# A change to a kernel

A Trainium2 kernel in raw Bass. Each change is traced through the code before it is run; then its result is given, and at the end why.

## The inputs

From the reference program:

~~~python
D_MODEL = 1024
BATCH = 1
SEQ = 2048
DEPTH = 1
DEC_BATCH = 8
DEC_SEQ = 8
PAST_LEN = 4096
PAGE_SIZE = 128
HEAD_DIM = 64
H_A = 4
H_B = 6
H_C = 6
D_A = H_A * HEAD_DIM
D_B = H_B * HEAD_DIM
D_C = H_C * HEAD_DIM
D_MIX = D_A + D_B + D_C
D_FF = 4 * D_MODEL
DILATIONS = ((128, 1), (512, 4), (2048, 16))
MAX_WINDOW = 2048
BLK = 128
MLSTM_CHUNK = 128
RMS_EPS = 1e-6
SB_BIAS_INIT = -8.0
PROJ_SIZES = (D_A, D_A, D_A, D_A, H_A, H_A, D_B, D_B, D_B, D_C, D_C, D_C)
PROJ_COLS = sum(PROJ_SIZES)
kernel_name = 'hymba_mlstm_dilated_stickbreaking_step'
_drawn_inputs = setup_inputs
def setup_inputs(seed: int = 0) -> dict:
    key = jax.random.key(seed)
    ks = jax.random.split(key, 24)
    nrm = jax.random.normal
    n_pages = PAST_LEN // PAGE_SIZE
    n_phys = (DEC_BATCH * n_pages * 5) // 4
    wb = min(MAX_WINDOW, PAST_LEN)
    page_table = jax.random.permutation(ks[9], n_phys)[:DEC_BATCH * n_pages]
    page_table = page_table.reshape(DEC_BATCH, n_pages).astype(jnp.int32)
    return {
        'x_prompt': nrm(ks[0], (BATCH, SEQ, D_MODEL), jnp.float32),
        'x_sample': nrm(ks[1], (DEC_BATCH, DEC_SEQ, D_MODEL), jnp.float32),
        'state_mlstm_c': 0.1 * nrm(ks[2], (DEPTH, DEC_BATCH, H_A, HEAD_DIM, HEAD_DIM), jnp.float32),
        'state_mlstm_n': 0.5 * nrm(ks[3], (DEPTH, DEC_BATCH, H_A, HEAD_DIM), jnp.float32),
        'state_mlstm_m': 0.5 * nrm(ks[4], (DEPTH, DEC_BATCH, H_A), jnp.float32),
        'cache_win_k': nrm(ks[5], (DEPTH, DEC_BATCH, wb, H_B, HEAD_DIM), jnp.float32),
        'cache_win_v': nrm(ks[6], (DEPTH, DEC_BATCH, wb, H_B, HEAD_DIM), jnp.float32),
        'cache_sb_k': nrm(ks[7], (DEPTH, n_phys, PAGE_SIZE, H_C, HEAD_DIM), jnp.float32),
        'cache_sb_v': nrm(ks[8], (DEPTH, n_phys, PAGE_SIZE, H_C, HEAD_DIM), jnp.float32),
        'page_table': page_table,
        'w_in': nrm(ks[10], (DEPTH, D_MODEL, PROJ_COLS), jnp.float32) * D_MODEL ** -0.5,
        'b_igate': 0.1 * nrm(ks[11], (DEPTH, H_A), jnp.float32),
        'b_fgate': 3.0 + 0.1 * nrm(ks[12], (DEPTH, H_A), jnp.float32),
        'b_sb': SB_BIAS_INIT + 0.1 * nrm(ks[21], (DEPTH, H_C), jnp.float32),
        'g_mlstm': 1.0 + 0.05 * nrm(ks[13], (DEPTH, D_A), jnp.float32),
        'w_out': nrm(ks[14], (DEPTH, D_MIX, D_MODEL), jnp.float32) * D_MIX ** -0.5,
        'g_pre_mix': 1.0 + 0.05 * nrm(ks[15], (DEPTH, D_MODEL), jnp.float32),
        'g_post_mix': 1.0 + 0.05 * nrm(ks[16], (DEPTH, D_MODEL), jnp.float32),
        'g_pre_mlp': 1.0 + 0.05 * nrm(ks[17], (DEPTH, D_MODEL), jnp.float32),
        'g_post_mlp': 1.0 + 0.05 * nrm(ks[18], (DEPTH, D_MODEL), jnp.float32),
        'w_up': nrm(ks[19], (DEPTH, D_MODEL, D_FF), jnp.float32) * D_MODEL ** -0.5,
        'w_down': nrm(ks[20], (DEPTH, D_FF, D_MODEL), jnp.float32) * D_FF ** -0.5,
    }
def setup_inputs(seed=0):
    import zlib
    import numpy as np
    out = dict(_drawn_inputs(seed))
    spreads = {}
    factors = {'b_sb': 8.0}
    for name, (base, spread) in spreads.items():
        noise = np.random.default_rng([zlib.crc32(name.encode()), seed]).standard_normal(out[name].shape)
        drawn = base * np.exp(spread * noise) if base else spread * noise
        out[name] = __import__('jax').numpy.asarray(drawn.astype(out[name].dtype))
    for name, factor in factors.items():
        out[name] = (out[name] * factor).astype(out[name].dtype)
    return out
~~~

## The kernel

This version passes the check below. Parts that the changes do not touch are left out, as marked.

~~~python
from contextlib import ExitStack
import concourse.bass as bass
from concourse import mybir
F32 = mybir.dt.float32
F32R = mybir.dt.float32r
I32 = mybir.dt.int32
ALU = mybir.AluOpType
ACT = mybir.ActivationFunctionType
AX = mybir.AxisListType
P = 128
D = 1024
KD = D // P
# ... lines 13 to 17 left out
DB, DT = 8, 8
# ... lines 19 to 23 left out
PAGES, PAGE = 32, 128
# ... lines 25 to 35 left out
NATC = QC
# ... lines 37 to 46 stand in the diff
        n = 4
        for x in shape[1:]:
            n *= x
        tile = self.nc.alloc_sbuf_tensor_at(f"{self.phase}_{name}", shape, dt, offset=place[0])
        place[0] += -(-n // 32) * 32
        assert place[0] <= place[1]
        return tile
    def ps(self, name, shape):
        return self.ctx.enter_context(self.nc.psum_tensor(f"{self.phase}_{name}", shape, F32))
    def sem(self, name):
        self.sems.append(self.nc.alloc_semaphore(f"{self.phase}_{name}"))
        return self.sems[-1]
    def clear(self):
# ... lines 60 to 69 left out
def project_phase(nc, A, S, O, F):
    TILES = NT + 1
    WIDE = 3 * NC
    with ExitStack() as ctx:
        m = Mem(nc, ctx, "p1")
        WH, WL, first_free = [None, None], [None, None], []
# ... lines 76 to 80 left out
        WS = [m.sb(f"WS{i}", [P, WIDE]) for i in range(2)]
        g_pre = m.sb("g_pre", [P, KD])
        ident = m.sb("ident", [P, P])
        X = [m.sb(f"X{i}", [P, D]) for i in range(2)]
# ... lines 85 to 87 left out
        PT = [m.sb(f"PT{i}", [P, WIDE]) for i in range(2)]
# ... lines 89 to 183 left out
        consts = m.sem("consts")
        x_in = [m.sem(f"x_in{i}") for i in range(2)]
        h_in = [m.sem(f"h_in{i}") for i in range(3)]
        h_out = [m.sem(f"h_out{i}") for i in range(3)]
# ... lines 188 to 190 left out
        wl_ok = m.sem("wl_ok")
        turned = m.sem("turned")
# ... lines 193 to 203 left out
        RAW = PT + WS
# ... lines 205 to 300 left out
        def _(sp):
            sp.dma_start(g_pre[:, :], A["g_pre_mix"].rearrange("(k p) -> p k", p=P), allow_slow_non_contiguous=True).then_inc(g_in, 16)
            def weights(p, k):
                a, e = PASSES[p][0][0], PASSES[p][2][1]
                w = (p - 1) * KD + k
                if w >= 2:
                    sp.wait_ge(wl_ok, KD + w - 1)
                sp.dma_start(WS[k % 2][:, 0:e - a], A["w_in"][k * P:(k + 1) * P, a:e]).then_inc(ws_in[k % 2], 16)
# ... lines 309 to 523 left out
        def _(dve):
            dve.wait_ge(g_in, 16)
            def weights(p, k):
                n = PASSES[p][2][1] - PASSES[p][0][0]
                dve.wait_ge(wh_ok, (p - 1) * KD + k + 1)
                dve.scalar_tensor_tensor(out=WL[p % 2][:, k, 0:n], in0=WS[k % 2][:, 0:n], scalar=g_pre[:, k:k + 1],
                                         in1=WH[p % 2][:, k, 0:n].bitcast(F32), op0=ALU.mult, op1=ALU.subtract).then_inc(wl_ok, 1)
# ... lines 531 to 551 left out
            def gates(step):
# ... lines 553 to 576 left out
                if step == 4:
                    dve.wait_ge(pre_p, 3)
                    top = pre_ps[:, 2 * P:2 * P + CH4].rearrange("p (c h) -> p c h", h=HA)
# ... lines 580 to 829 left out
            ins.then_inc(tail, 1)
# ... lines 831 to 837 stand in the diff
        self.Q, self.K, self.bsb = m.at("Q", [P, SEQ], place), m.at("K", [P, SEQ], place), m.at("bsb", [P, HC], place)
        self.first_in = [m.sem(f"first_in{i}") for i in range(4)]
        self.b_in = m.sem("b_in")
    def load(self, eng, S, q):
        cols = slice(q * self.CH, (q + 1) * self.CH)
        eng.dma_start(self.Q[:, cols], S["qkT"][GC, :, cols]).then_inc(self.first_in[q], 16)
        eng.dma_start(self.K[:, cols], S["qkT"][GC + 3, :, cols]).then_inc(self.first_in[q], 16)
def stick_prompt_phase(nc, A, S, O, F):
    CH, QT_ = 512, 4
# ... lines 847 to 864 left out
    opening = [v for v in range(N) if v % QT_ == 0 and diagonal(v)]
# ... lines 866 to 871 stand in the diff
        PR = [m.sb(f"PR{i}", [P, QT_, 2, CH + 1]) for i in range(2)]
        W = [m.sb(f"W{i}", [P, QT_, 2, CH]) for i in range(NW)]
        T = [m.sb(f"T{i}", [P, CH]) for i in range(NT_)]
        m.sb("apart", [P, (F.last - nc.sbuf_base + 3) // 4])
        G = [m.sb(f"G{i}", [P, CH]) for i in range(NR)]
        R = [m.sb(f"R{i}", [P, CH + 1]) for i in range(NR)]
# ... lines 878 to 887 left out
        consts = m.sem("consts")
# ... lines 889 to 905 left out
        def turned(eng, v, h):
# ... lines 907 to 911 left out
        def _(pool):
# ... lines 913 to 922 left out
            def weights(s, h):
                (x, i), u, w = steps[s], 2 * s + h, width(s)
                pool.wait_ge(p_ok, u + 1)
                pool.wait_ge(g_ok, u + 1)
                if x >= NW:
                    pool.wait_ge(t_ok, 2 * QT_ * (x - NW + 1))
                pool.tensor_tensor(W[x % NW][:, i, h, 0:w], G[u % NR][:, 0:w], PR[x % 2][:, i, h, 1:w + 1], ALU.mult).then_inc(w_ok, 1)
# ... lines 930 to 933 left out
        def _(sp):
# ... lines 935 to 938 left out
            def load(g):
                i = g % 2
                if g >= 2:
                    sp.wait_ge(av_ok, opening[4 * (g - 1)])
                sp.dma_start(Q[i][:, :], S["qkT"][g + GC:g + GC + 1, :, 0:SEQ].rearrange("a p t -> p (a t)")).then_inc(qkv_in[i], 16)
                sp.dma_start(K[i][:, :], S["qkT"][g + GC + 3:g + GC + 4, :, 0:SEQ].rearrange("a p t -> p (a t)")).then_inc(qkv_in[i], 16)
                sp.dma_start(V[i][:, :, :], O["p_sv"][:, g * P:(g + 1) * P].rearrange("(b p) n -> p b n", p=P)).then_inc(qkv_in[i], 16)
# ... lines 946 to 1081 left out
def dilated_prompt_phase(nc, A, S, O, T):
# ... lines 1083 to 1114 left out
    def pieces(b, u):
# ... lines 1116 to 1131 left out
    with ExitStack() as ctx:
        m = Mem(nc, ctx, "pb")
        Q = [m.sb(f"Q{i}", [P, SEQ]) for i in range(3)]
        K = [m.sb(f"K{i}", [P, SEQ]) for i in range(3)]
# ... lines 1136 to 1152 left out
        consts = m.sem("consts")
# ... lines 1154 to 1293 left out
        def _(act):
            act.preload_act_table_set("natural_log_exp_and_others")
            def weights(j):
                b, us = pair(j)
                x = EX[j % NE]
                act.wait_ge(sub_ok, j + 1)
                w = [width(b, u) for u in us]
                if w[0] == w[1]:
                    ins = act.activation(x[:, :, 0:w[0]], x[:, :, 0:w[0]], ACT.Exp, scale=SCALE)
                else:
                    act.activation(x[:, 0, 0:w[0]], x[:, 0, 0:w[0]], ACT.Exp, scale=SCALE)
                    ins = act.activation(x[:, 1, 0:w[1]], x[:, 1, 0:w[1]], ACT.Exp, scale=SCALE)
                ins.then_inc(e_ok, 1)
            def high(h, i):
                c = slice(i * 512, (i + 1) * 512)
                if h == 0:
                    act.wait_ge(first_in[i], 64)
                elif i == 0:
                    act.wait_ge(qk_in[h % 3], 64 * (h // 3 + (h % 3 > 0)))
                    if h >= 2:
                        act.wait_ge(sa_ok, upto(h - 2, CY - 1))
                act.activation(QH[h % 2][:, c], Q[h % 3][:, c], ACT.Copy)
                act.activation(KH[h % 2][:, c], K[h % 3][:, c], ACT.Copy).then_inc(h_ok, 1)
# ... lines 1317 to 1462 left out
# ... lines 1463 to 1469 stand in the diff
        self.QT = m.at("QT", [P, 2, NS], place)
        self.KZ = m.at("KZ", [P, 2, 2, NS], place)
        self.C0 = m.at("C0", [HD + 1, DB, HA, HD], place)
        self.VX = m.at("VX", [NS, HA, HD + 1], place)
# ... lines 1474 to 1484 left out
    def load(self, eng, A, S):
# ... lines 1486 to 1538 left out
class CachedWindow:
    NK, TL = 3, 10
    def __init__(self, nc, ctx):
        m = Mem(nc, ctx, "cw")
        self.K = [m.sb(f"K{i}", [P, self.TL, NB]) for i in range(self.NK)]
        self.V = [m.sb(f"V{i}", [P, self.TL, NB]) for i in range(self.NK)]
        self.k_in = [m.sem(f"k_in{i}") for i in range(self.NK)]
        self.v_in = [m.sem(f"v_in{i}") for i in range(self.NK)]
    def load(self, eng, b, dst, src, landed):
        i, seq = b % self.NK, src[b, :, :]
        far = seq[0:1536, :].rearrange("(n r) c -> n r c", r=16)[:, 0:8, :]
        eng.dma_start(dst[i][:, 0:4, :], far[0:64].rearrange("n (a j) c -> n a (j c)", a=2)).then_inc(landed[i], 16)
        eng.dma_start(dst[i][:, 4:6, :], far[64:96].rearrange("n (a j) c -> n a (j c)", a=4)).then_inc(landed[i], 16)
        eng.dma_start(dst[i][:, 6:self.TL, :], seq[1536:WIN, :].rearrange("(p j) c -> p j c", j=4)).then_inc(landed[i], 16)
def mlstm_sample_phase(nc, A, S, O, W, T):
# ... lines 1554 to 1559 stand in the diff
        f, nf, ig, lf, bb, aa, am, gg, ng, m1, dn, sq, rs = (
            m.sb(x, [NS, HA]) for x in ("f", "nf", "ig", "lf", "bb", "aa", "am", "gg", "ng", "m1", "dn", "sq", "rs"))
# ... lines 1562 to 1583 left out
        turned, ct_ok, qm_ok, vx_ok = m.sem("turned"), m.sem("ct_ok"), m.sem("qm_ok"), m.sem("vx_ok")
# ... lines 1585 to 1797 left out
class PagedCache:
    NP, NG, EARLY = 8, 4, 3
    def __init__(self, nc, ctx, W, pages):
        m = Mem(nc, ctx, "pg")
        self.nc, self.last_page = nc, pages - 1
        self.table = m.sb("table", [1, DB * PAGES], I32)
        self.K = [W.K[2], W.K[0], W.K[1]]
        self.V = [W.V[2], W.V[0], W.V[1]]
        self.t_in = m.sem("t_in")
        self.k_in = [m.sem(f"k_in{i}") for i in range(self.NG)]
        self.v_in = [m.sem(f"v_in{i}") for i in range(self.NG)]
# ... lines 1809 to 1812 left out
    def load(self, eng, dst, src, landed, pages, q):
        for r in range(self.NP):
            eng.dma_start(dst[q][:, r, :], src[bass.ds(pages[self.NP - 1 - r], 1), :, :].rearrange("a p c -> p (a c)")).then_inc(landed[q], 16)
# ... lines 1816 to 1830 left out
def dilated_sample_phase(nc, A, S, O, W, G):
    PAIRS, HT_, TL, HW = 3, 2 * DT, W.TL, 32
    R, KEYS = PAIRS * HW, TL * P
    COLS_ = KEYS + DT
# ... lines 1835 to 1837 left out
    NK, FA, FV = W.NK, (NBANK + 1) // 2, NBANK // 2
    with ExitStack() as ctx:
        m = Mem(nc, ctx, "sd")
        K, V, k_in, v_in = W.K, W.V, W.k_in, W.v_in
# ... lines 1842 to 1847 left out
        Z = [m.sb(f"Z{i}", [R, COLS_]) for i in range(2)]
        PT = [m.sb(f"PT{i}", [P, TL + 1, R]) for i in range(2)]
# ... lines 1850 to 2067 left out
def stick_sample_phase(nc, A, S, O, G):
    NP, PAIRS, HT_ = G.NP, 3, 2 * DT
    NG, C = PAGES // NP, PAIRS * HT_
    N, HW = DB * NG, 32
    BANKS = 3
    FROM_ACT = (0, 2, 4)
    with ExitStack() as ctx:
# ... lines 2075 to 2087 left out
        E = m.sb("E", [P, NP, C])
        L = [m.sb(f"L{i}", [P, NP, C]) for i in range(2)]
        SL = [m.sb(f"SL{i}", [P, NP + 1, C]) for i in range(2)]
        AR = m.sb("AR", [P, NP, C])
        T = [m.sb(f"T{i}", [P, NP, PAIRS, HW]) for i in range(2)]
        SI = m.sb("SI", [P, DB, C])
# ... lines 2094 to 2108 left out
        consts = m.sem("consts")
# ... lines 2110 to 2194 left out
        def _(act):
# ... lines 2196 to 2206 left out
            def weights(n):
                act.wait_ge(ar_ok, n + 1)
                if n == 0:
                    act.wait_ge(pad_ok, 1)
                act.activation(T[n % 2][:, :, :, 0:HT_], AR[:, :, :].rearrange("p r (g c) -> p r g c", g=PAIRS), ACT.Exp).then_inc(a_ok, 1)
# ... lines 2212 to 2242 left out
        def _(dve):
# ... lines 2244 to 2304 left out
            for n in range(N):
# ... lines 2306 to 2319 left out
                src = SI[:, b, :] if q == 0 else SL[1 - s][:, NP, :]
# ... lines 2321 to 2342 left out
        def _(pe):
# ... lines 2344 to 2437 left out
            cumulate(N - 1)
# ... lines 2439 to 2447 stand in the diff
        g_post = m.sb("g_post", [P, D])
# ... lines 2449 to 2451 left out
        Y = [m.sb(f"Y{i}", [P, KD, P]) for i in range(2)]
# ... lines 2453 to 2464 stand in the diff
        wh_ok = m.sem("wh_ok")
        wl_ok = m.sem("wl_ok")
        g_in = m.sem("g_in")
        consts = m.sem("consts")
# ... lines 2469 to 2473 left out
        sq_ok = m.sem("sq_ok")
# ... lines 2475 to 2477 left out
        x1_ok = m.sem("x1_ok")
        xn_ok = m.sem("xn_ok")
        turned = m.sem("turned")
        h_ok = m.sem("h_ok")
        x1_out = [m.sem(f"x1_out{i}") for i in range(2)]
        h_out = [m.sem(f"h_out{i}") for i in range(2)]
# ... lines 2484 to 2486 left out
        def _(sp):
# ... lines 2488 to 2491 left out
            def load(t):
                s, cols = t % 2, slice(t * P, t * P + P)
                if t >= 2:
                    sp.wait_ge(yl_ok, t - 1)
                sp.dma_start(Y[s][:, :, :], S["yT"][:, :, cols].rearrange("g p t -> p g t")).then_inc(y_in[s], 16)
# ... lines 2497 to 2514 left out
            for t in range(TILES):
                s = t % 2
                if t + 2 < TILES:
                    load(t + 2)
                    load_x(t + 2)
                sp.wait_ge(x1_ok, t + 1)
# ... lines 2521 to 2526 stand in the diff
        @block.gpsimd
        def _(pool):
# ... lines 2529 to 2533 left out
            def high(t):
                s = t % 2
                pool.wait_ge(y_in[s], 16 * (t // 2 + 1))
                if t >= 2:
                    pool.wait_ge(z_ok, t - 1)
# ... lines 2539 to 2544 stand in the diff
            for k in range(KD):
                act.wait_ge(w_in[k % 4], 16 * (k // 4 + 1))
                act.activation(WH[:, k, :], W[k % 4][:, :], ACT.Copy).then_inc(wh_ok, 1)
# ... lines 2548 to 2560 stand in the diff
                s = t % 2
                dve.wait_ge(yh_ok, t + 1)
                dve.tensor_tensor(YL[s][:, :, :], Y[s][:, :, :], YH[s][:, :, :].bitcast(F32), ALU.subtract).then_inc(yl_ok, 1)
            low(0)
            for k in range(KD):
                dve.wait_ge(wh_ok, k + 1)
                dve.tensor_tensor(WL[:, k, :], W[k % 4][:, :], WH[:, k, :].bitcast(F32), ALU.subtract).then_inc(wl_ok, 1)
            low(1)
            dve.wait_ge(g_in, 32)
            for t in range(TILES):
                s = t % 2
# ... lines 2572 to 2586 stand in the diff
                dve.tensor_scalar(XN[s][:, :], X1[s][:, :], st[s][:, 5:6], None, ALU.mult).then_inc(xn_ok, 1)
                dve.wait_ge(turned, t + 1)
                if t >= 2:
                    dve.wait_ge(h_out[s], 16 * (t // 2))
# ... lines 2591 to 2595 left out
        def _(pe):
# ... lines 2597 to 2611 left out
            def turn(t):
# ... lines 2613 to 2616 left out
                for k in range(KD):
                    ins = pe.transpose(HP[:, k // 4, (k % 4) * P:(k % 4 + 1) * P], XN[s][:, k * P:(k + 1) * P], ident[:, :])
                ins.then_inc(turned, 1)
            project(0)
            for t in range(TILES):
# ... lines 2622 to 2640 stand in the diff
        for g in range(NG):
# ... lines 2642 to 2666 left out
    for q in range(TQ):
        u, i = divmod(2 + 3 * q, 7)
# ... lines 2669 to 2681 stand in the diff
        WL = [m.sb(f"WL{i}", [P, 4, P], F32R) for i in range(RW)]
        UH = [m.sb(f"UH{i}", [P, 2, CH], F32R) for i in range(3)]
        UL = [m.sb(f"UL{i}", [P, 2, CH], F32R) for i in range(3)]
        V = m.sb("V", [P, H])
# ... lines 2686 to 2698 stand in the diff
        tt_ok = m.sem("tt_ok")
        th_ok = m.sem("th_ok")
        tl_ok = m.sem("tl_ok")
        sc_ok = m.sem("sc_ok")
        wh_ok = m.sem("wh_ok")
        wl_ok = m.sem("wl_ok")
# ... lines 2705 to 2715 left out
        turned = m.sem("turned")
        sq_ok = m.sem("sq_ok")
# ... lines 2718 to 2723 left out
        def up_bank(i):
            return UP[i // 2][:, i % 2, 0:H]
# ... lines 2726 to 2729 left out
        def piece(c, kk, b):
            if c == 0:
                return acc[:, kk + 4 * (b // 2), b % 2 * H:(b % 2 + 1) * H]
            return RAW[kk % 2][:, b, :]
        def x_tile(c, q):
            if c < NCH - 1:
                return RAW[0][:, :, :].rearrange("p a n -> p (a n)")[:, 0:D]
            if q < 4:
                return WU[q // 2][:, 4 * (q % 2):4 * (q % 2) + 4, :].rearrange("p k n -> p (k n)")
            return SC[:, 2 * (q - 4):2 * (q - 4) + 2, :, :].rearrange("p s k n -> p (s k n)")
# ... lines 2740 to 2746 stand in the diff
            kind, c, x, i = units[w]
# ... lines 2748 to 2767 left out
        def _(sp):
            def up(u):
                c, p = divmod(u, PAIRS)
                if u >= 2:
                    c0, p0 = divmod(u - 2, PAIRS)
                    sp.wait_ge(wl_ok, block(c0, p0, "A22") + 1)
                    sp.wait_ge(sc_ok, 4 * (u - 1))
                sp.dma_start(WU[u % 2][:, :, :], A["w_up"][:, 2 * p * P:(2 * p + 2) * P].rearrange("(k p) n -> p k n", p=P)).then_inc(wu_in[u % 2], 16)
            def down(d):
                c, r = divmod(d, NG * KD)
                g, j = divmod(r, KD)
                if d >= RB:
                    c0, r0 = divmod(d - RB, NG * KD)
                    sp.wait_ge(wl_ok, number["D", c0, r0 // KD, r0 % KD] + 1)
                sp.dma_start(WD[d % RB][:, :, :], A["w_down"][4 * g * P:(4 * g + 4) * P, j * P:(j + 1) * P].rearrange("(f p) n -> p f n", p=P)).then_inc(wd_in[d % RB], 16)
            def load_h(c, kk, landed):
                for half in range(2):
                    if c == 0:
                        to = acc[:, kk + 4 * half, :]
                    else:
                        to = RAW[kk % 2][:, 2 * half:2 * half + 2, :].rearrange("p a n -> p (a n)")
                    sp.dma_start(to, S["hT"][kk + 4 * half:kk + 4 * half + 1, :, c * CH:(c + 1) * CH].rearrange("a p t -> p (a t)")).then_inc(landed, 16)
            def load_x(c, q):
                rows = rows_of(c, q)
                sp.dma_start(x_tile(c, q)[0:rows, :], S["x1"][c * CH + q * P:c * CH + q * P + rows, :]).then_inc(x_in, 16)
# ... lines 2793 to 2807 stand in the diff
                        d = down_block(c, x, i) + RB
                        if d < NCH * NG * KD:
# ... lines 2810 to 2816 stand in the diff
                            q = turn_at[x, i - 2] if (x, i - 2) in turn_at else turn_at[x - 1, i + 5]
# ... lines 2818 to 2828 left out
            sp.wait_ge(wl_ok, number["U", NCH - 1, PAIRS - 1, 6] + 1)
# ... lines 2830 to 2835 left out
        def _(pool):
            pool.memset(eps[:, :], EPS).then_inc(consts, 1)
            pool.memset(ident[:, :], 0.0).then_inc(consts, 1)
            pool.wait_ge(consts, 2)
# ... lines 2840 to 2851 stand in the diff
                    if e == 1:
                        pool.wait_ge(tt_ok, t + 1)
# ... lines 2854 to 2860 stand in the diff
                    for kk in range(4):
                        tokens(c + 1, kk)
# ... lines 2863 to 2869 stand in the diff
                for dst, src in (("s_wk", "cache_win_k"), ("s_wv", "cache_win_v")):
                    to = O[dst][b:b + 1, j * rows:(j + 1) * rows, :].rearrange("b (a w) c -> (b a) (w c)", w=5)
                    of = A[src][b:b + 1, j * rows + DT:(j + 1) * rows + DT, :].rearrange("b (a w) c -> (b a) (w c)", w=5)
                    act.dma_start(to, of).then_inc(moved, 16)
            def high(w):
                if w >= len(units):
                    return
                if w >= RW:
                    act.wait_ge(mm_ok, w - RW + 1)
# ... lines 2879 to 2894 stand in the diff
                t = C[2 * f + n][:, :]
                i = hidden_count(u, k)
                if k == 1:
# ... lines 2898 to 2900 left out
                    act.activation(t, up_bank(0), ACT.Relu).then_inc(r_ok, 1)
# ... lines 2902 to 2905 left out
                act.activation(t, t, ACT.Square).then_inc(s_ok, 1)
# ... lines 2907 to 2910 left out
                act.activation(UH[u % 3][:, f, n * H:(n + 1) * H], t, ACT.Copy).then_inc(uh_ok, 1)
            def keep(c, p):
# ... lines 2913 to 2915 left out
                act.activation(V[:, :], up_bank(0), ACT.Copy).then_inc(p1_ok, 1)
            def first_sum(c, g, j, n):
                i = ((c * NG + g) * KD + j) * 2 + n
                if n == 0:
                    act.wait_ge(dn_ok, i // 2 + 1)
# ... lines 2921 to 2927 stand in the diff
            def square(c, q):
                t, rows = c * TQ + q, rows_of(c, q)
                act.wait_ge(turned, t + 1)
                if t:
                    act.wait_ge(y_ok, t)
# ... lines 2933 to 2945 stand in the diff
                    w = number[kind, c, x, i]
                    high(w + AHEAD)
# ... lines 2948 to 2977 left out
        def _(dve):
            def sums(c, p, names):
# ... lines 2980 to 2984 left out
                for name, x, y, op in (("S1", a["A21"], a["A22"], ALU.add), ("S3", a["A11"], a["A21"], ALU.subtract),
# ... lines 2986 to 2988 left out
                    if u:
                        dve.wait_ge(wl_ok, block(*divmod(u - 1, PAIRS), name) + 1)
# ... lines 2991 to 2995 left out
            def low(w):
                if w >= len(units):
                    return
# ... lines 2999 to 3009 stand in the diff
                dve.wait_ge(uh_ok, hidden_count(u, k))
                cols = slice(n * H, (n + 1) * H)
                dve.tensor_tensor(UL[u % 3][:, f, cols], C[2 * f + n][:, :], UH[u % 3][:, f, cols].bitcast(F32), ALU.subtract).then_inc(ul_ok, 1)
            def combine(c, p, i):
                u = pair(c, p)
                dve.wait_ge(mm_ok, number["U", c, p, i] + 1)
                if i == 1:
                    dve.wait_ge(p1_ok, u + 1)
                    dve.tensor_tensor(V[:, :], up_bank(1), V[:, :], ALU.add).then_inc(v_ok, 1)
# ... lines 3019 to 3028 left out
            def later_sum(c, g, j, n):
# ... lines 3030 to 3036 left out
                dve.tensor_tensor(a, down_bank(i), a, ALU.add).then_inc(ev_v, 1)
            def finish(c, q):
# ... lines 3039 to 3045 left out
# ... lines 3046 to 3057 stand in the diff
                for i in range(7 if kind == "U" else KD):
                    w = number[kind, c, x, i]
                    low(w + AHEAD)
# ... lines 3061 to 3086 left out
        def _(pe):
            def product(out, hi, lo, rhi, rlo, first, last):
                pe.matmul(out, hi, rhi, start=first, stop=False, skip_group_check=True)
                pe.matmul(out, hi, rlo, start=False, stop=False, skip_group_check=True)
                return pe.matmul(out, lo, rhi, start=False, stop=last, skip_group_check=True)
            def up(c, p, i):
# ... lines 3093 to 3105 left out
                    pe.wait_ge(v_ok, 2 * u + 2)
# ... lines 3107 to 3115 stand in the diff
                w = number["D", c, g, j]
                pe.wait_ge(wl_ok, w + 1)
                if j == 0:
                    pe.wait_ge(ul_ok, 4 * (pair(c, GRP * g + GRP - 1) + 1))
                for n in range(2):
# ... lines 3121 to 3125 left out
                    for f in range(4):
                        s = pair(c, GRP * g + f // 2) % 3
                        cols = slice(n * H, (n + 1) * H)
                        ins = product(down_bank(i), WH[w % RW][:, f, :], WL[w % RW][:, f, :], UH[s][:, f % 2, cols], UL[s][:, f % 2, cols],
                                      f == 0, f == 3)
# ... lines 3131 to 3136 stand in the diff
                    pe.wait_ge(zn_ok, t - back + 1)
                out = turned_tile(c, q)
# ... lines 3139 to 3145 stand in the diff
                        up(c, x, i)
# ... lines 3147 to 3152 left out
def build(nc, A, O):
    S = {name: nc.dram_tensor(f"scratch_{name}", shape, F32).ap() for name, shape in (
        ("nat", (TP, NATC)),
        ("xh", (NT + 1, P, D)),
        ("xl", (NT + 1, P, D)),
        ("qkT", (GROUPS, P, TP)),
        ("bm", (HB, 3, SEQ)),
# ... lines 3160 to 3163 left out
    with ExitStack() as ctx:
        F = FirstPair(nc, ctx)
        project_phase(nc, A, S, O, F)
        stick_prompt_phase(nc, A, S, O, F)
    with ExitStack() as ctx:
        with ExitStack() as inner:
            T = SampleState(nc, inner)
            dilated_prompt_phase(nc, A, S, O, T)
            W = CachedWindow(nc, ctx)
            mlstm_sample_phase(nc, A, S, O, W, T)
# ... lines 3174 to 3181 stand in the diff
        ("cache_win_k", "cache_win_k", (DB, WIN, NB)), ("cache_win_v", "cache_win_v", (DB, WIN, NB)),
# ... lines 3183 to 3196 left out
def kernel(**inputs):
# ... lines 3198 to 3201 left out
    arrays, A, O = {}, {}, {}
# ... lines 3203 to 3207 left out
    for name, shape, _ in _OUTS:
        O[name] = nc.dram_tensor(f"out_{name}", shape, F32, kind="ExternalOutput").ap()
# ... lines 3210 to 3212 left out
~~~

## The check

Each version is built for the chip and then run in the instruction-level simulator with its race detector on. The run must end, and the outputs must be finite and agree with the reference within bounds. A version can fail by a data race, a semaphore race, a deadlock, NaN or inf, wrong values, a read of memory that it has not written, or a refusal by the build. The simulator fills memory that was never written with NaN and refuses most reads of bytes that still belong to an earlier tile. The race detector takes semaphore waits and drains, with what follows from them, as order. Queue order serves between TensorE's matmuls and transposes, except in the row-tile case below; on another engine it does not order a compute instruction's write after an earlier compute instruction's read, whatever the distance. It also counts as data races, when nothing orders them, two engines on one PSUM bank and 32-partition quadrant, reads included; two matmuls from different row tiles of one tiling mode into one bank and quadrant; and two Pool instructions in which different Q7 cores both read or both write the same 16 partitions, the cores being counted from each operand's start partition. A wait on an engine's compute instruction covers its earlier compute instructions. Most reads of SBUF or PSUM bytes last written under another tensor's name are refused, padding included.

## Change 1, to the kernel above

~~~diff
--- before.py
+++ after.py
@@ -37,10 +37,13 @@
 GA, GC, GB = 0, 4, 10
 GROUPS = 16
 class Mem:
-    def __init__(self, nc, ctx, phase):
+    def __init__(self, nc, ctx, phase, kept=False):
         self.nc, self.ctx, self.phase = nc, ctx, phase
         self.sems = []
-        ctx.callback(self.clear)
+        if not kept:
+            ctx.callback(self.clear)
+    def adopt(self, other):
+        self.sems.extend(other.sems)
     def sb(self, name, shape, dt=F32):
         return self.ctx.enter_context(self.nc.sbuf_tensor(f"{self.phase}_{name}", shape, dt))
     def at(self, name, shape, place, dt=F32):
@@ -831,7 +834,7 @@
 class FirstPair:
     CH = 512
     def __init__(self, nc, ctx):
-        m = Mem(nc, ctx, "fp")
+        self.mem = m = Mem(nc, ctx, "fp", kept=True)
         self.last = -(-nc.sbuf_base // 32) * 32 + 16 * KD * 3 * NC
         self.first = self.last - 8 * SEQ - 32
         place = [self.first, self.last]
@@ -866,6 +869,7 @@
     closing = [v - 1 for v in opening[1:]] + [N - 1]
     with ExitStack() as ctx:
         m = Mem(nc, ctx, "pc")
+        m.adopt(F.mem)
         Q = [F.Q, m.sb("Q1", [P, SEQ])]
         K = [F.K, m.sb("K1", [P, SEQ])]
         V = [m.sb(f"V{i}", [P, SEQ // P, P]) for i in range(2)]
@@ -1463,7 +1467,7 @@
 class SampleState:
     LOADS = 9 + DB
     def __init__(self, nc, ctx):
-        m = Mem(nc, ctx, "st")
+        self.mem = m = Mem(nc, ctx, "st", kept=True)
         place = [nc.sbuf_usable_end // 32 * 32 - 19 * 1024, nc.sbuf_usable_end // 32 * 32]
         self.first = place[0]
         self.X = m.at("X", [NS, QB - KA], place)
@@ -1554,6 +1558,7 @@
     E1, ROUNDS = HD + 1, 4
     with ExitStack() as ctx:
         m = Mem(nc, ctx, "ms")
+        m.adopt(T.mem)
         eps = m.sb("eps", [NS, 1])
         gm = T.gm
         CT = m.sb("CT", [P, DB, HA, HD + 1])
@@ -2439,9 +2444,66 @@
             values(N - 1)
             pe.wait_ge(ar_ok, N)
             fold_out(DB - 1)
-def mix_out_phase(nc, A, S, O):
+class FirstChunk:
+    CH, H, EARLY = 704, 352, 3
+    RHS = ("B11", "T2", "T3", "T1", "B21", "T4", "B22")
+    PREP = ("T1", "T2", "T3", "T4", "B11", "B21", "B22")
+    def __init__(self, nc, ctx):
+        self.mem = m = Mem(nc, ctx, "fc", kept=True)
+        H, low, top = self.H, -(-nc.sbuf_base // 32) * 32, nc.sbuf_usable_end // 32 * 32
+        self.TH, self.TL = [None] * 4, [None] * 4
+        self.first = top - 8 * 7 * 4 * H
+        split = [self.first, top]
+        for kk in (3, 2, 1, 0):
+            self.TL[kk] = m.at(f"TL{kk}", [P, 7, H], split, F32R)
+            self.TH[kk] = m.at(f"TH{kk}", [P, 7, H], split, F32R)
+        self.low = low
+        weights, pieces = [low, low + 16 * D], [low, low + 16 * D]
+        self.WU = [m.at(f"WU{i}", [P, KD, 2 * P], weights) for i in range(2)]
+        self.RAW = m.at("RAW", [P, 4, H], pieces)
+        self.C = [m.at(f"C{i}", [P, H], pieces) for i in range(4)]
+        self.wu_in = [m.sem(f"wu_in{i}") for i in range(2)]
+        self.raw_in, self.tt_ok, self.th_ok, self.tl_ok = (m.sem(x) for x in ("raw_in", "tt_ok", "th_ok", "tl_ok"))
+    def whole(self, name):
+        return self.RAW[:, {"B11": 0, "B21": 2, "B22": 3}[name], :]
+    def load(self, eng, S, kk):
+        if kk:
+            eng.wait_ge(self.tl_ok, 7 * kk)
+        for half in range(2):
+            to = self.RAW[:, 2 * half:2 * half + 2, :].rearrange("p a n -> p (a n)")
+            eng.dma_start(to, S["hT"][kk + 4 * half:kk + 4 * half + 1, :, 0:self.CH].rearrange("a p t -> p (a t)")).then_inc(self.raw_in, 16)
+    def weights(self, eng, A, u):
+        eng.wait_ge(self.tl_ok, 7 * self.EARLY)
+        eng.dma_start(self.WU[u][:, :, :], A["w_up"][:, 2 * u * P:(2 * u + 2) * P].rearrange("(k p) n -> p k n", p=P)).then_inc(self.wu_in[u], 16)
+    def differences(self, pool, kk):
+        b, C = [self.RAW[:, j, :] for j in range(4)], self.C
+        pool.wait_ge(self.raw_in, 32 * (kk + 1))
+        if kk:
+            pool.wait_ge(self.tl_ok, 7 * kk)
+        pool.tensor_tensor(C[0][:, :], b[1], b[0], ALU.subtract).then_inc(self.tt_ok, 1)
+        pool.wait_ge(self.tt_ok, 4 * kk + 1)
+        pool.tensor_tensor(C[1][:, :], b[3], C[0][:, :], ALU.subtract).then_inc(self.tt_ok, 1)
+        pool.tensor_tensor(C[2][:, :], b[3], b[1], ALU.subtract).then_inc(self.tt_ok, 1)
+        pool.wait_ge(self.tt_ok, 4 * kk + 2)
+        pool.tensor_tensor(C[3][:, :], b[2], C[1][:, :], ALU.subtract).then_inc(self.tt_ok, 1)
+    def high(self, act, kk):
+        for e, name in enumerate(self.PREP):
+            if e < 4:
+                act.wait_ge(self.tt_ok, 4 * kk + e + 1)
+            src = self.C[e][:, :] if e < 4 else self.whole(name)
+            act.activation(self.TH[kk][:, self.RHS.index(name), :], src, ACT.Copy).then_inc(self.th_ok, 1)
+    def low_part(self, dve, kk, es):
+        for e in es:
+            name = self.PREP[e]
+            j = self.RHS.index(name)
+            dve.wait_ge(self.th_ok, 7 * kk + e + 1)
+            src = self.C[e][:, :] if e < 4 else self.whole(name)
+            dve.tensor_tensor(self.TL[kk][:, j, :], src, self.TH[kk][:, j, :].bitcast(F32), ALU.subtract).then_inc(self.tl_ok, 1)
+def mix_out_phase(nc, A, S, O, E):
     with ExitStack() as ctx:
         m = Mem(nc, ctx, "p3")
+        assert nc.sbuf_base <= E.low
+        m.sb("level", [P, (E.low - nc.sbuf_base + 3) // 4 or 1])
         W = [m.sb(f"W{i}", [P, D]) for i in range(4)]
         WH = m.sb("WH", [P, KD, D], F32R)
         WL = m.sb("WL", [P, KD, D], F32R)
@@ -2453,12 +2515,11 @@
         YH = [m.sb(f"YH{i}", [P, KD, P], F32R) for i in range(2)]
         YL = [m.sb(f"YL{i}", [P, KD, P], F32R) for i in range(2)]
         X = [m.sb(f"X{i}", [P, D]) for i in range(2)]
-        V = m.sb("V", [P, D])
         X1 = [m.sb(f"X1{i}", [P, D]) for i in range(2)]
         XN = [m.sb(f"XN{i}", [P, D]) for i in range(2)]
         H = [m.sb(f"H{i}", [P, KD, P]) for i in range(2)]
-        sq = m.sb("sq", [P, D])
         st = [m.sb(f"st{i}", [P, 6]) for i in range(2)]
+        assert nc.sbuf_base <= E.first + 8 * 7 * E.H
         Z = [m.ps(f"Z{i}", [P, 2, 512]) for i in range(2)]
         HP = m.ps("HP", [P, 2, 512])
         w_in = [m.sem(f"w_in{i}") for i in range(4)]
@@ -2521,6 +2582,15 @@
                 sp.dma_start(S["x1"][t * P:t * P + P, :], X1[s][:, :]).then_inc(x1_out[s], 16)
                 sp.wait_ge(h_ok, t + 1)
                 sp.dma_start(S["hT"][:, :, t * P:t * P + P].rearrange("g p t -> p g t"), H[s][:, :, :]).then_inc(h_out[s], 16)
+                if t == 7:
+                    sp.wait_ge(wl_ok, KD)
+                    for i in range(2):
+                        sp.wait_ge(h_out[i], 16 * 3)
+                if t in (8, 10, 12):
+                    E.load(sp, S, (t - 8) // 2)
+                if t == 14:
+                    for u in range(2):
+                        E.weights(sp, A, u)
             for s in range(2):
                 sp.wait_ge(x1_out[s], 16 * (TILES // 2 + (s < TILES % 2)))
                 sp.wait_ge(h_out[s], 16 * (TILES // 2 + (s < TILES % 2)))
@@ -2539,6 +2609,8 @@
                 pool.tensor_copy(YH[s][:, :, :], Y[s][:, :, :]).then_inc(yh_ok, 1)
             for t in range(TILES):
                 high(t)
+                if t in (10, 12, 14):
+                    E.differences(pool, (t - 10) // 2)
         @block.scalar
         def _(act):
             act.wait_ge(consts, 3)
@@ -2548,13 +2620,17 @@
             for t in range(TILES):
                 s = t % 2
                 act.wait_ge(z_ok, t + 1)
-                act.activation(sq[:, :], Z[s][:, :, :].rearrange("p a b -> p (a b)"), ACT.Square, accum_out=st[s][:, 0:1]).then_inc(sq_ok, 1)
+                if t >= 2:
+                    act.wait_ge(turned, t - 1)
+                act.activation(XN[s][:, :], Z[s][:, :, :].rearrange("p a b -> p (a b)"), ACT.Square, accum_out=st[s][:, 0:1]).then_inc(sq_ok, 1)
                 act.wait_ge(sq_ok, 2 * t + 1)
                 act.activation(st[s][:, 1:2], st[s][:, 0:1], ACT.Sqrt, scale=1.0 / D, bias=eps[:, :]).then_inc(root_ok, 1)
                 act.wait_ge(x1_ok, t + 1)
-                act.activation(sq[:, :], X1[s][:, :], ACT.Square, accum_out=st[s][:, 3:4]).then_inc(sq_ok, 1)
+                act.activation(XN[s][:, :], X1[s][:, :], ACT.Square, accum_out=st[s][:, 3:4]).then_inc(sq_ok, 1)
                 act.wait_ge(sq_ok, 2 * t + 2)
                 act.activation(st[s][:, 4:5], st[s][:, 3:4], ACT.Sqrt, scale=1.0 / D, bias=eps[:, :]).then_inc(root_ok, 1)
+                if t in (9, 11, 13):
+                    E.high(act, (t - 9) // 2)
         @block.vector
         def _(dve):
             def low(t):
@@ -2572,15 +2648,19 @@
                 dve.wait_ge(root_ok, 2 * t + 1)
                 dve.reciprocal(st[s][:, 2:3], st[s][:, 1:2]).then_inc(rec_ok, 1)
                 dve.wait_ge(rec_ok, 2 * t + 1)
-                dve.scalar_tensor_tensor(out=V[:, :], in0=Z[s][:, :, :].rearrange("p a b -> p (a b)"), scalar=st[s][:, 2:3],
+                if t >= 2:
+                    dve.wait_ge(x1_out[s], 16 * (t // 2))
+                dve.scalar_tensor_tensor(out=X1[s][:, :], in0=Z[s][:, :, :].rearrange("p a b -> p (a b)"), scalar=st[s][:, 2:3],
                                          in1=g_post[:, :], op0=ALU.mult, op1=ALU.mult).then_inc(v_ok, 1)
                 dve.wait_ge(v_ok, t + 1)
                 dve.wait_ge(x_in[s], 16 * (t // 2 + 1) + (16 if t == NT else 0))
-                if t >= 2:
-                    dve.wait_ge(x1_out[s], 16 * (t // 2))
-                dve.tensor_tensor(X1[s][:, :], V[:, :], X[s][:, :], ALU.add).then_inc(x1_ok, 1)
+                dve.tensor_tensor(X1[s][:, :], X1[s][:, :], X[s][:, :], ALU.add).then_inc(x1_ok, 1)
                 if t + 2 < TILES:
                     low(t + 2)
+                if t in (9, 11, 13):
+                    E.low_part(dve, (t - 9) // 2, range(4))
+                if t in (10, 12, 14):
+                    E.low_part(dve, (t - 10) // 2, range(4, 7))
                 dve.wait_ge(root_ok, 2 * t + 2)
                 dve.reciprocal(st[s][:, 5:6], st[s][:, 4:5]).then_inc(rec_ok, 1)
                 dve.wait_ge(rec_ok, 2 * t + 2)
@@ -2622,19 +2702,21 @@
                 if t + 1 < TILES:
                     project(t + 1)
                 turn(t)
-def mlp_phase(nc, A, S, O):
+def mlp_phase(nc, A, S, O, E):
     CH, H = 704, 352
     NCH = (SEQ + NS) // CH
     PAIRS, GRP = KF // 2, 2
     NG = PAIRS // GRP
     RW, RB, AHEAD = 4, 3, 3
     TQ = 6
-    RHS = ("B11", "T2", "T3", "T1", "B21", "T4", "B22")
-    PREP = ("T1", "T2", "T3", "T4", "B11", "B21", "B22")
+    RHS = E.RHS
     BANK = (0, 1, 2, 3, 0, 2, 3)
     LHS = ("A11", "S2", "S3", "S1", "A12", "A22", "S4")
     SUMS = ("S1", "S3", "S2", "S4")
-    TE = 28
+    def prepared(c, kk):
+        return 7 * (4 * c + kk - E.EARLY if c else kk - E.EARLY)
+    def operands(c):
+        return ("B11", "T1", "T2", "T3", "B21", "T4", "B22") if c == 0 else E.PREP
     segs = []
     for c in range(NCH):
         segs += [("U", c, 0), ("U", c, 1)]
@@ -2669,13 +2751,13 @@
         turn_at[u, i] = q
     with ExitStack() as ctx:
         m = Mem(nc, ctx, "p4")
+        m.adopt(E.mem)
+        TH, TL, WU, wu_in = E.TH, E.TL, E.WU, E.wu_in
+        m.sb("apart", [P, (E.low + 16 * D - nc.sbuf_base + 3) // 4])
         g_post = m.sb("g_post", [P, D])
         eps = m.sb("eps", [P, 1])
         ident = m.sb("ident", [P, P])
-        TH = m.sb("TH", [P, 7, 4, H], F32R)
-        TL = m.sb("TL", [P, 7, 4, H], F32R)
         RAW = [m.sb(f"RAW{i}", [P, 4, H]) for i in range(2)]
-        WU = [m.sb(f"WU{i}", [P, KD, 2 * P]) for i in range(2)]
         SC = m.sb("SC", [P, 4, 4, P])
         WD = [m.sb(f"WD{i}", [P, 4, P]) for i in range(RB)]
         WH = [m.sb(f"WH{i}", [P, 4, P], F32R) for i in range(RW)]
@@ -2686,13 +2768,13 @@
         C = [m.sb(f"C{i}", [P, H]) for i in range(4)]
         acc = m.sb("acc", [P, KD, CH])
         st = [m.sb(f"st{i}", [P, 3]) for i in range(2)]
+        assert nc.sbuf_base <= E.first
         UP = [m.ps(f"UP{i}", [P, 2, 512]) for i in range(2)]
         DP = [m.ps(f"DP{i}", [P, 2, 512]) for i in range(2)]
         consts = m.sem("consts")
         moved = m.sem("moved")
-        wu_in = [m.sem(f"wu_in{i}") for i in range(2)]
         wd_in = [m.sem(f"wd_in{i}") for i in range(RB)]
-        h0_in = [m.sem(f"h0_in{i}") for i in range(4)]
+        h0_in = m.sem("h0_in")
         raw_in = [m.sem(f"raw_in{i}") for i in range(2)]
         x_in = m.sem("x_in")
         g_in = m.sem("g_in")
@@ -2740,7 +2822,7 @@
         Y = RAW[1][:, :, :].rearrange("p a n -> p (a n)")[:, 0:D]
         def pieces_in(eng, c, kk):
             if c == 0:
-                eng.wait_ge(h0_in[kk], 32)
+                eng.wait_ge(h0_in, 32)
             else:
                 eng.wait_ge(raw_in[kk % 2], 32 * (2 * (c - 1) + kk // 2 + 1))
         def weight_block(w):
@@ -2793,15 +2875,13 @@
             def store(c, q):
                 sp.wait_ge(y_ok, c * TQ + q + 1)
                 sp.dma_start(target(c, q), x_tile(c, q)[0:rows_of(c, q), :]).then_inc(y_out, 16)
-            for kk in range(4):
-                load_h(0, kk, h0_in[kk])
-                if kk < 2:
-                    up(kk)
+            for kk in range(E.EARLY, 4):
+                load_h(0, kk, h0_in)
             for d in range(RB):
                 down(d)
             for kind, c, x in segs:
                 if kind == "U" and x == 0 and c:
-                    sp.wait_ge(tl_ok, TE * (c + 1))
+                    sp.wait_ge(tl_ok, prepared(c + 1, 0))
                     load_x(c - 1, 0)
                 for i in range(7 if kind == "U" else KD):
                     if kind == "D":
@@ -2810,7 +2890,7 @@
                             down(d)
                         if x == NG - 1 and c + 1 < NCH and i in (2, 4):
                             kk = i // 2 + 1
-                            sp.wait_ge(tl_ok, TE * (c + 1) + 7 * (kk - 1))
+                            sp.wait_ge(tl_ok, prepared(c + 1, kk - 1))
                             load_h(c + 1, kk, raw_in[kk % 2])
                     else:
                         if c and x >= 0 and (x, i - 2) in turn_at or c and (x - 1, i + 5) in turn_at:
@@ -2840,12 +2920,12 @@
             pool.affine_select(out=ident[:, :], in_=ident[:, :], compare_op=ALU.not_equal, fill=1.0, base=0,
                                pattern=[[-1, P]], channel_multiplier=1).then_inc(consts, 1)
             def tokens(c, kk):
-                n, t = TE * c + 7 * kk, 4 * (4 * c + kk)
+                n, t = prepared(c, kk), prepared(c, kk) // 7 * 4
                 pieces_in(pool, c, kk)
                 b = [piece(c, kk, j) for j in range(4)]
                 last = None
                 for e, (out, x, y) in enumerate(((C[0], b[1], b[0]), (C[1], b[3], C[0][:, :]), (C[2], b[3], b[1]), (C[3], b[2], C[1][:, :]))):
-                    if kk:
+                    if c and kk:
                         pool.wait_ge(tl_ok, n - 7 + e + 1)
                     elif c and e == 0:
                         pool.wait_ge(ul_ok, 4 * c * PAIRS)
@@ -2854,7 +2934,7 @@
                     if e == 3:
                         pool.wait_ge(tt_ok, t + 2)
                     pool.tensor_tensor(out[:, :], x, y, ALU.subtract).then_inc(tt_ok, 1)
-            for kk in range(4):
+            for kk in range(E.EARLY, 4):
                 tokens(0, kk)
             for kind, c, x in segs:
                 if kind == "D" and x == NG - 1 and c + 1 < NCH:
@@ -2863,7 +2943,6 @@
         @block_.scalar
         def _(act):
             act.dma_start(g_post[:, :], row_bcast(A["g_post_mlp"], P)).then_inc(g_in, 16)
-            act.wait_ge(consts, 3)
             def move(i):
                 b, j = divmod(i, 8)
                 rows = (WIN - DT) // 8
@@ -2879,16 +2958,17 @@
                 weight_ready(act, w)
                 act.activation(WH[w % RW][:, :, :], weight_block(w), ACT.Copy).then_inc(wh_ok, 1)
             def tokens(c, kk, e):
-                name = PREP[e]
+                name = operands(c)[e]
                 if c:
                     act.wait_ge(mm_ok, number["U", c - 1, PAIRS - 1, 6] + 1)
-                if e < 4:
-                    act.wait_ge(tt_ok, 4 * (4 * c + kk) + e + 1)
-                    src = C[e][:, :]
+                if name[0] == "T":
+                    i = int(name[1])
+                    act.wait_ge(tt_ok, prepared(c, kk) // 7 * 4 + i)
+                    src = C[i - 1][:, :]
                 else:
                     pieces_in(act, c, kk)
                     src = piece(c, kk, {"B11": 0, "B21": 2, "B22": 3}[name])
-                act.activation(TH[:, RHS.index(name), kk, :], src, ACT.Copy).then_inc(th_ok, 1)
+                act.activation(TH[kk][:, RHS.index(name), :], src, ACT.Copy).then_inc(th_ok, 1)
             def hidden(c, p, k):
                 u = pair(c, p)
                 f, n = ((1, 1), (0, 0), (1, 0), (0, 1))[k]
@@ -2921,7 +3001,7 @@
                 else:
                     act.wait_ge(mm_ok, number["D", c, g, j] + 1)
                 if c == 0:
-                    act.wait_ge(tl_ok, TE)
+                    act.wait_ge(tl_ok, prepared(1, 0))
                 else:
                     act.wait_ge(turned, c * TQ)
                 act.activation(acc[:, j, n * H:(n + 1) * H], down_bank(i), ACT.Copy).then_inc(ev_a, 1)
@@ -2933,13 +3013,16 @@
                 act.activation(Y[0:rows, :], turned_tile(c, q)[0:rows, :, :].rearrange("p a b -> p (a b)"), ACT.Square,
                                accum_out=st[t % 2][0:rows, 0:1]).then_inc(sq_ok, 1)
                 act.wait_ge(sq_ok, t + 1)
+                if t == 0:
+                    act.wait_ge(consts, 3)
                 act.activation(st[t % 2][0:rows, 1:2], st[t % 2][0:rows, 0:1], ACT.Sqrt, scale=1.0 / D,
                                bias=eps[0:rows, :]).then_inc(root_ok, 1)
-            for w in range(AHEAD):
-                high(w)
-            for kk in range(4):
-                for e in range(7):
+            high(0)
+            for e in range(7):
+                for kk in range(E.EARLY, 4):
                     tokens(0, kk, e)
+                if e in (1, 2):
+                    high(e)
             moves, before = 0, None
             for kind, c, x in segs:
                 for i in range(7 if kind == "U" else KD):
@@ -2999,11 +3082,11 @@
                 dve.wait_ge(wh_ok, w + 1)
                 dve.tensor_tensor(WL[w % RW][:, :, :], weight_block(w), WH[w % RW][:, :, :].bitcast(F32), ALU.subtract).then_inc(wl_ok, 1)
             def tokens(c, kk, e):
-                name = PREP[e]
-                dve.wait_ge(th_ok, TE * c + 7 * kk + e + 1)
-                src = C[e][:, :] if e < 4 else piece(c, kk, {"B11": 0, "B21": 2, "B22": 3}[name])
+                name = operands(c)[e]
+                dve.wait_ge(th_ok, prepared(c, kk) + e + 1)
+                src = C[int(name[1]) - 1][:, :] if name[0] == "T" else piece(c, kk, {"B11": 0, "B21": 2, "B22": 3}[name])
                 j = RHS.index(name)
-                dve.tensor_tensor(TL[:, j, kk, :], src, TH[:, j, kk, :].bitcast(F32), ALU.subtract).then_inc(tl_ok, 1)
+                dve.tensor_tensor(TL[kk][:, j, :], src, TH[kk][:, j, :].bitcast(F32), ALU.subtract).then_inc(tl_ok, 1)
             def hidden(c, p, k):
                 u = pair(c, p)
                 f, n = ((1, 1), (0, 0), (1, 0), (0, 1))[k]
@@ -3046,12 +3129,16 @@
                 dve.wait_ge(zn_ok, t + 1)
                 dve.wait_ge(x_in, 16 * (t + 1) if c < NCH - 1 else 16 * NCH * TQ)
                 dve.tensor_tensor(x[0:rows, :], Y[0:rows, :], x[0:rows, :], ALU.add).then_inc(y_ok, 1)
-            sums(0, 0, SUMS)
-            for w in range(AHEAD):
-                low(w)
-            for kk in range(4):
-                for e in range(7):
+            low(0)
+            for e in range(7):
+                for kk in range(E.EARLY, 4):
                     tokens(0, kk, e)
+                if e == 0:
+                    sums(0, 0, SUMS[:3])
+                if e in (1, 2):
+                    low(e)
+                if e == 3:
+                    sums(0, 0, SUMS[3:])
             dve.wait_ge(g_in, 16)
             before = None
             for kind, c, x in segs:
@@ -3107,9 +3194,9 @@
                 if i == 6:
                     pe.wait_ge(c_ok, 3 * u + 1)
                 for kk in range(4):
-                    if p == 0:
-                        pe.wait_ge(tl_ok, TE * c + 7 * kk + PREP.index(RHS[i]) + 1)
-                    ins = product(up_bank(BANK[i]), WH[w % RW][:, kk, :], WL[w % RW][:, kk, :], TH[:, i, kk, :], TL[:, i, kk, :],
+                    if p == 0 and (c or kk >= E.EARLY):
+                        pe.wait_ge(tl_ok, prepared(c, kk) + operands(c).index(RHS[i]) + 1)
+                    ins = product(up_bank(BANK[i]), WH[w % RW][:, kk, :], WL[w % RW][:, kk, :], TH[kk][:, i, :], TL[kk][:, i, :],
                                   kk == 0 and i < 4, kk == 3)
                 ins.then_inc(mm_ok, 1)
             def down(c, g, j):
@@ -3131,6 +3218,8 @@
                     ins.then_inc(mm_ok if n else dn_ok, 1)
             def turn(c, q):
                 rows, t = rows_of(c, q), c * TQ + q
+                if t == 0:
+                    pe.wait_ge(consts, 3)
                 summed(pe, (c + 1) * NG * KD * 2 - 1)
                 back = 2 if c < NCH - 1 else 4
                 if q >= back:
@@ -3139,7 +3228,6 @@
                 for k in range(KD):
                     ins = pe.transpose(out[0:rows, k // 4, (k % 4) * P:(k % 4 + 1) * P], acc[:, k, q * P:q * P + rows], ident[:, :])
                 ins.then_inc(turned, 1)
-            pe.wait_ge(consts, 3)
             for kind, c, x in segs:
                 for i in range(7 if kind == "U" else KD):
                     if kind == "U":
@@ -3174,8 +3262,10 @@
         G = PagedCache(nc, ctx, W, A["cache_sb_k"].shape[0])
         dilated_sample_phase(nc, A, S, O, W, G)
         stick_sample_phase(nc, A, S, O, G)
-    mix_out_phase(nc, A, S, O)
-    mlp_phase(nc, A, S, O)
+    with ExitStack() as ctx:
+        E = FirstChunk(nc, ctx)
+        mix_out_phase(nc, A, S, O, E)
+        mlp_phase(nc, A, S, O, E)
 _INS = [("x_prompt", "x_prompt", (SEQ, D)), ("x_sample", "x_sample", (NS, D)),
         ("state_c", "state_mlstm_c", (DB, HA, HD, HD)), ("state_n", "state_mlstm_n", (DB, HA, HD)),
         ("state_m", "state_mlstm_m", (DB, HA)),
~~~

### Trace

1. The hunks, in order.
 - `Mem`: a `kept` flag drops the exit callback, and `adopt` appends another `Mem`'s semaphores.
 - `FirstPair`, `SampleState`: kept; their semaphores are adopted by "pc" and "ms".
 - `FirstChunk`: fixed-offset TH/TL per kk at the top; WU, and RAW plus C over the same 16·D bytes at the bottom; six semaphores.
 - `mix_out_phase`: a `level` pad; V and sq removed; squares go to XN, the scaled Z to X1; SP, Pool, ACT and DVE gain chunk-0 work for kk 0..2.
 - `mlp_phase`: TH, TL, WU and wu_in come from E; counts go through `prepared`; the chunk-0 order comes from `operands`; only kk=3 is prepared here; consts waits move; the sums are split.
 - `build`: E spans both phases.

2. Semaphore lifetimes. F's printed semaphores are made in its constructor, before `m.adopt(F.mem)`. T is adopted in "ms", its last printed user. E's six are not cleared between p3 and p4, so wu_in = 16 survives to be waited on. The body of `clear` is left out. Nothing printed uses F or T after the adopting phase.

3. Top region. TH[kk] and TL[kk] each take 7·352·4 = 9856 bytes, so four pairs take 78848 = 8·7·4·352, exactly `split`. The order 3,2,1,0 puts kk=3 lowest. The assertion in mix_out allows `E.first + 8*7*E.H`, which is E.first + 19712, the end of the kk=3 pair. May a p3 tensor overlap kk=3? Yes, but p3 only writes kk 0..2, so the limit is right.

4. Space. p3: W 16384, WH and WL 65536, g_post 4096, seven pairs of 8192 = 57344, st 64, plus a few hundred for eps and ident: about 144000 above low. With 212992 usable the limit is 153856. p4 after WU: 4640 + RAW 11264 + SC 8192 + WD 6144 + WH/WL 16384 + UH/UL 33792 + V 1408 + C 5632 + acc 22528 + st 64 = 110048. With 16384 that is 126432 above low, against E.first = 134144. The old layout held the same 110048 + 16384 + 78848 = 205280 above its base, so only rounding to 32 bytes is added. Fits unless the base is beyond about 7.7 KB.

5. Bottom region. RAW 5632 + C 5632 = 11264 lies over W. SP at t=7 waits `wl_ok, KD`; each WL subtraction waited wh_ok, so ACT's and DVE's reads of W are over. If `level` takes its minimum, W starts slightly higher and the argument is unchanged. RAW is written by DMA and C by Pool before being read, under their own names.

6. Does the load see finished hT? Columns 0..703 are tiles 0..5. SP waits h_out[0] and h_out[1] at 48, but tiles 6 and 7 have been issued on them too. Could tile 6's partial increments supply the 48? DVE waits `h_out[s], 16 * (t // 2)` = 48 before producing H for t=6 and t=7, and SP stores only after h_ok. The 48 was complete before those stores existed. No mixed increments.

7. Pipeline for kk=0. SP loads at t=8. Pool runs `differences` after high(10), waiting raw_in 32. ACT `high` at t=9 waits tt_ok 1..4. DVE at t=9 does low(11) first, needing yh_ok 12, so Pool must pass differences(0) and high(11). Tile 11 is loaded at the head of SP's t=9, after h_ok 9, and needs yl_ok 10, given at DVE t=7. high(11) needs z_ok 10, project(9), already done. ACT's high comes after its second Sqrt of t=9 and, besides tt_ok 1..4, needs only x1_ok 10, given before low(11). No cycle.

8. kk=1 and kk=2. E.load(1) at SP t=10 waits tl_ok 7; DVE's e=4..6 at t=10 come before its h_ok 11, which SP has already awaited. E.load(2) at t=12 likewise needs 14. DVE t=13 does low(15), needing high(15), behind differences(2) at Pool t=14, which needs raw_in 96 and tl_ok 14: both available from t=12. Weights at t=14 need tl_ok 21, given in DVE t=14 before h_ok 15. low(16) needs load(16), at the head of SP's t=14, ahead of that wait. It drains.

9. Reuse of RAW and C. tl_ok 7·kk implies each DVE read; each waited th_ok, so ACT is done; ACT waited tt_ok 4·kk, so Pool is done with RAW, C[0] and C[1]. Pool's C[1] waits for tt_ok 4kk+1 and C[3] for 4kk+2. WU overwrites the same bytes only after 21. All closed by tl_ok.

10. XN as scratch. ACT's first square at t waits `turned, t - 1`: turn(t-2) has read XN[s]. PE issues project(t) before turn(t-1) but after turn(t-2), so z_ok cannot block it. The second square waits sq_ok 2t+1. DVE's XN write waits root_ok 2t+2, behind both squares.

11. X1 in place. The first write waits x1_out 16·(t//2), covering the DMA read. ACT's read is covered by root_ok. DVE's own read for XN at t-2 needs more than queue order: DVE waited `turned` for t-2, which follows PE's use of XN. The add waits v_ok t+1. Z is read with the same v_ok increment, so the bank's release is unchanged.

12. mlp counts. prepared(0,3)=0, prepared(1,0)=7, prepared(1,1)=14; each old count drops by 21 and tt by 12. PE waits tl_ok for kk=3 only; with the order B11,T1,T2,T3,B21,T4,B22 product i=1 waits for 3, i=3 for 2, i=5 for 6. kk 0..2 were finished before SP passed tl_ok 21 in p3, and the phase end separates them. The barrier lines are left out.

13. Opening order. ACT: high(0), B11, T1, high(1), T2, high(2). high(1) uses S2, needing DVE's first three sums. DVE: low(0), B11's low part, then S1,S3,S2. B11 needs only ACT's first token, so high(1) is fed; low(1) follows T1, low(2) follows T2, then S4 after T3. No cycle; Pool waits only h0_in and its own counts.

14. C is reused by `hidden`. T4 sits in C[3] and is now prepared sixth; hidden k=0 also writes C[3]. Can it overtake DVE's read of T4? C22 needs DVE's combines, which follow all chunk-0 tokens on DVE, and a wait on such a combine covers the earlier reads. The wait itself is left out (it falls among the omitted lines of `hidden`). k=1 writes C[0] from bank 0 after product i=4, whose tl_ok 5 covers T1's read at 2. For c≥1, `operands` is PREP, so Pool's n-7+e+1 still names the right C.

15. Remaining moves. acc is overwritten only after tl_ok 7, when all kk=3 pieces are read. ident is first read by turn t=0 and eps by the first Sqrt; both now wait consts 3 there. wu_in's first 16 comes from E.weights, replacing up(0) and up(1). Whether an omitted line still names TE cannot be told.

16. Weighing. The riskiest accesses are WU over RAW and C, closed by `tl_ok, 7 * self.EARLY`, and the hT read at t=8, closed by DVE's h_out waits. The residue is the hidden `clear` and the C[3] wait in `hidden`. No fault follows from the printed lines, so a pass is the forecast.

Verdict before the run: it passes the check (chance of passing: 80 in 100).

### Result

The version passed the check. It also gave the right result on a Trainium2 chip.

## Why change 1 passed

A near version deadlocked:

~~~text
DeadlockException: Deadlock detected!
simulate(): machine quiescent with 21 timeline(s) still parked — deadlock:
  core 0 I-26120: parked on SemWait { wait: SyncWait { sync_type: semaphore, id: 108, ant_name: Some("fc_tl_ok"), wait_mode: sem_ge_imm, wait_value: Some(7), wait_reg: None }, receive_overhead_ns: 0 }
  core 0 I-26232: parked on SemWait { wait: SyncWait { sync_type: semaphore, id: 114, ant_name: Some("p3_y_in0"), wait_mode: sem_ge_imm, wait_value: Some(112), wait_reg: None }, receive_overhead_ns: 8 }
[cut]
~~~

From that version to this one:

~~~diff
--- before.py
+++ after.py
@@ -2587,6 +2587,6 @@
                     for i in range(2):
                         sp.wait_ge(h_out[i], 16 * 3)
-                if t in (7, 9, 11):
-                    E.load(sp, S, (t - 7) // 2)
+                if t in (8, 10, 12):
+                    E.load(sp, S, (t - 8) // 2)
                 if t == 14:
                     for u in range(2):
~~~

The easiest place to break is where SP puts `E.load`, because SP also issues the tile loads that the rest of the pipeline needs. `load(t + 2)` stands at the head of SP's trip. `E.load(1)` waits `tl_ok` 7, and DVE completes 7 only in its t=10 trip, in `E.low_part(dve, (t - 10) // 2, range(4, 7))`, after `low(12)`.

Here `if t in (8, 10, 12):` puts `E.load(1)` in SP's t=10 trip. `load(12)` is already issued, and SP has passed `sp.wait_ge(h_ok, t + 1)` = 11, which DVE raises after that low part. The wait is already met.

The near version's `(7, 9, 11)` puts it in t=9, with `load(12)` still behind it. The cycle, from the code: SP waits `tl_ok` 7; Pool's `high(12)` waits `y_in[0]` at 16·(12//2+1) = 112; DVE's `low(12)` waits `yh_ok` 13 and stands before the low part, so `tl_ok` stays at 4. The message shows both ends, `fc_tl_ok` 7 and `p3_y_in0` 112. It names no engines: I-26120 is likely SP and I-26232 likely Pool.

The trace in hindsight. The forecast was right. Step 8 decided it: "DVE's e=4..6 at t=10 come before its h_ok 11, which SP has already awaited" is exactly what the near version lost. Step 7's "at the head of SP's t=9" traces the same pattern for tile 11. Step 16 ranks two other accesses as riskiest and does not name this wait.

The recounts hold: 78848 and 110048 bytes, `tl_ok` 7, 14 and 21, and the drops of 21 and 12.

Step 2 (`clear`), step 4 (the SBUF base), step 12 (the phase end), step 14 (the wait in `hidden`) and step 15 (a leftover TE) rested on left-out lines or assumptions. The pass settles these doubts for the simulator; the correct chip run is separate evidence for that run.

To carry over. When a wait for another engine's progress is added to the queue that also issues the pipeline's loads, list the loads still behind it and check that the awaited increment needs none of them, counting what the other engine does earlier in the same trip.
